# A change to a kernel

A Trainium2 kernel in raw Bass. Each change is traced through the code before it is run; then its result is given, and at the end why.

## The inputs

From the reference program:

~~~python
D_MODEL = 1024
BATCH = 1
SEQ = 256
DEPTH = 1
N_META = 16
EPS = 1e-6
SB_HEADS = 8
SB_HEAD_DIM = D_MODEL // 16
SB_WIDTH = SB_HEADS * SB_HEAD_DIM
SB_BLOCK = 128
GLA_HEADS = 4
GLA_DV = D_MODEL // 8
GLA_DK = GLA_DV // 2
GLA_WIDTH = GLA_HEADS * GLA_DV
GLA_KW = GLA_HEADS * GLA_DK
GLA_GATE_RANK = 16
GLA_TAU = 16.0
GLA_CHUNK = 64
MIX_WIDTH = SB_WIDTH + GLA_WIDTH
IN_SPLITS = [SB_WIDTH, SB_WIDTH, SB_WIDTH, GLA_KW, GLA_KW, GLA_WIDTH, GLA_WIDTH, GLA_GATE_RANK]
IN_COLS = sum(IN_SPLITS)
PEER_HEADS = 8
PEER_NKEYS = 128
PEER_TOPK = 16
PEER_QDIM = 128
PEER_HALF = PEER_QDIM // 2
N_EXPERTS = PEER_NKEYS * PEER_NKEYS
PEER_BLOCK = 256
N_HEADS = 8
HEAD_DIM = 128
ATTN_WIDTH = N_HEADS * HEAD_DIM
N_IDX_HEADS = 8
IDX_DIM = 64
TOPK_MAX = 256
CONV_WIDTH = D_MODEL
CONV_K = 3
D_FF = ((8 * D_MODEL // 3 + 255) // 256) * 256
Q_BLOCK = 128
IDX_SCALE = (N_IDX_HEADS ** -0.5) * (IDX_DIM ** -0.5)
PROJ_WIDTH = int(sum(_PROJ_SIZES))
_drawn_inputs = setup_inputs
def setup_inputs(seed=0):
    out = dict(first_inputs(seed))
    for name, value in second_inputs(seed + 1).items():
        if name != "x":
            out[name + "_2"] = value
    return out
def setup_inputs(seed=0):
    import zlib
    import numpy as np
    out = dict(_drawn_inputs(seed))
    spreads = {}
    factors = {'norm_ffn_g_2': 4.068, 'norm_final_g_2': 2.824}
    for name, (base, spread) in spreads.items():
        noise = np.random.default_rng([zlib.crc32(name.encode()), seed]).standard_normal(out[name].shape)
        drawn = base * np.exp(spread * noise) if base else spread * noise
        out[name] = __import__('jax').numpy.asarray(drawn.astype(out[name].dtype))
    for name, factor in factors.items():
        out[name] = (out[name] * factor).astype(out[name].dtype)
    return out
~~~

## The kernel

This version passes the check below. Parts that the changes do not touch are left out, as marked.

~~~python
import math
from contextlib import ExitStack
import numpy as np
import concourse.bass as bass
from concourse import mybir
F32 = mybir.dt.float32
F32R = mybir.dt.float32r
BF16 = mybir.dt.bfloat16
U32 = mybir.dt.uint32
ALU = mybir.AluOpType
ACT = mybir.ActivationFunctionType
AX = mybir.AxisListType
P = 128
D = 1024
C = D // P
META = 16
REAL = 256
# ... lines 18 to 26 left out
PH, NKEYS, TOPK = 8, 128, 16
CHAINS = 2 * PH
SLOTS = CHAINS * TOPK
# ... lines 30 to 43 left out
BLOCK = 1024
# ... lines 45 to 74 left out
BANKS = 4
WORK = 30020
# ... lines 77 to 83 stand in the diff
BEFORE = [[BANK[:g].count(bank) for bank in range(BANKS)] for g in range(TILES + 1)]
FEAT_AT = [10, 11, 8, 9, 4, 5, 6, 7, 0, 1, 2, 3, 12, 13, 14, 15]
# ... lines 86 to 92 left out
def build(nc, stream, rows_dram, small_dram, keys_dram, kiwi_dram, gain_dram, x_dram, gain_rows_dram, meta_2_dram, out_dram):
    with ExitStack() as ctx:
        def sb(name, shape, dt=F32):
            return ctx.enter_context(nc.sbuf_tensor(name, shape, dt))
        def sem(name):
            return ctx.enter_context(nc.semaphore(name))
        ps = ctx.enter_context(nc.psum_tensor("ps", [P, 8, 512], F32))
# ... lines 100 to 108 left out
        x_wide = sb("x_wide", [P, 2 * C * T], F32R)
        x_hi, x_lo = x_wide[:, 0:C * T], x_wide[:, C * T:]
        x_peer = sb("x_peer", [P, C * REAL], F32R)
        peer_root = sb("peer_root", [P, 2])
        keys_sb = sb("keys_sb", [P, KEYS_COLS])
        small = sb("small", [P, SMALL_COLS])
        norm1_gain = sb("norm1_gain", [P, C])
        ones = sb("ones", [P, P])
        eps = sb("eps", [P, 1])
# ... lines 118 to 125 stand in the diff
        x_meta = x_meta_parts[:, :].rearrange("p (c r m) -> p c r m", c=C, r=2)
        spare = sb("spare", [P, 2 * T])
        var, rstd = spare[:, 0:T], spare[:, T:2 * T]
# ... lines 129 to 191 left out
        route = {}
# ... lines 193 to 207 left out
        qp = route["qp"].rearrange("p (h t) -> p h t", h=PH)
        sc = route["sc"].rearrange("p (c n) -> p c n", c=CHAINS)
# ... lines 210 to 233 left out
        ffa = carve([("ffa", FF * REAL), ("sg", 2 * REAL), ("up", 2 * REAL), ("low", RING * REAL), ("out", 2 * D), ("gain", D), ("final_sq", 2 * D), ("final", 8)])
# ... lines 235 to 240 left out
        final_sum, final_rstd = ffa["final"][:, 0:2], ffa["final"][:, 2:4]
        half_sum, half_mean = ffa["final"][:, 4:5], ffa["final"][:, 5:6]
# ... lines 243 to 249 stand in the diff
            return parks[b - EARLY] if b in PARKED else ring[:, b % RING, :]
        def rings_before(b):
            return b // RING - len([p for p in PARKED if p < b and p % RING == b % RING])
# ... lines 253 to 259 left out
        vec_step, act_step, pool_step = sem("vec_step"), sem("act_step"), sem("pool_step")
        tile_ready = sem("tile_ready")
# ... lines 262 to 267 stand in the diff
        kbd_ready, z0_ready, z_ready, z_taken, soft_ready, sp_ready, s_ready, d_ready, a_ready = (
            sem(n) for n in ("kbd_ready", "z0_ready", "z_ready", "z_taken", "soft_ready", "sp_ready",
                             "s_ready", "d_ready", "a_ready"))
        vbd_ready, sb_out_ready, sb_mixed, pe_used_sp, sp_hi_ready, sp_lo_ready, exact_ready = (
            sem(n) for n in ("vbd_ready", "sb_out_ready", "sb_mixed", "pe_used_sp", "sp_hi_ready", "sp_lo_ready", "exact_ready"))
# ... lines 273 to 280 stand in the diff
            sem(n) for n in ("gla_masked", "gla_out_ready", "silu_ready", "gla_mixed"))
        residual, meta_values_ready = sem("residual"), sem("meta_values_ready")
        first_scores_ready, first_scores_taken = sem("first_scores_ready"), sem("first_scores_taken")
        key_scores_ready, key_scores_taken, tops_shifted, tops_exp, experts_chosen, gates_ready = (
            sem(n) for n in ("key_scores_ready", "key_scores_taken", "tops_shifted", "tops_exp",
# ... lines 286 to 289 left out
        row_used, dotted, diag_ready, x_turned = (
            sem(n) for n in ("row_used", "dotted", "diag_ready", "x_turned"))
        gains_landed = sem("gains_landed")
        tok_scaled, tok_rooted, tok_kept, tok_normed, tok_turned, kept_turned, tok_squared, raw_squared = (
# ... lines 294 to 301 stand in the diff
            sem(n) for n in ("kiwi_ready", "kiwi_taken", "idx_ready", "idx_taken"))
# ... lines 303 to 311 left out
        gate_silu, hidden_ready = sem("gate_silu"), sem("hidden_ready")
# ... lines 313 to 318 stand in the diff
        HIDDEN0 = 2 * (X_ATTN + 1)
        AT_MIXED, AT_FFN = C, 2 * C
        def split_hi(act, b, turn=None):
# ... lines 322 to 324 left out
            if b in PARKED:
                act.wait_ge(norm1_and_parked, 16 + 16 * len(PARKED))
# ... lines 327 to 332 left out
            nc.scalar.activation(as_parked(b, w_hi[:, k, :]), raw_block(b), ACT.Copy).then_inc(w_hi_ready, 1)
# ... lines 334 to 340 left out
        def operand_hi(act, n, src, ready, value, each=1, halves=(0, 1), parts=None):
            parts = parts or x_parts[src.shape[2]]
            for half in halves:
# ... lines 344 to 346 left out
                nc.scalar.activation(parts[0][:, c, :], src[:, c, :], ACT.Copy).then_inc(x_hi_ready, 1)
        def operand_lo(dve, n, src, halves=(0, 1), parts=None):
# ... lines 349 to 371 left out
        def _(sp):
            at = SMALL["norm1"][0]
            sp.dma_start(norm1_gain[:, :], small_dram[:, at:at + C]).then_inc(norm1_and_parked, 16)
            for piece in range(4):
                sp.dma_start(res[:, 2 * piece:2 * piece + 2, :].rearrange("p c t -> p (c t)"),
                             x_dram[:, 2 * T * piece:2 * T * (piece + 1)]).then_inc(x_landed[piece], 16)
            sp.dma_start(small[:, :], small_dram).then_inc(small_landed, 16)
# ... lines 379 to 386 stand in the diff
                    for k in range(RING):
                        sp.wait_ge(w_lo_ready, i * RING + (k + 1 - RING))
                        sp.dma_start(ring[:, k, :], stream[i * RING + k]).then_inc(landed[k], 16)
                if first == 1:
# ... lines 391 to 396 stand in the diff
                        sp.wait_ge(w_lo_ready, b + 1 - RING)
                        sp.dma_start(ring[:, b % RING, :], stream[b]).then_inc(landed[b % RING], 16)
            for b in range(BLOCKS // RING * RING, BLOCKS):
                sp.wait_ge(w_lo_ready, b + 1 - RING)
                sp.dma_start(ring[:, b % RING, :], stream[b]).then_inc(landed[b % RING], 16)
            for n in range(4):
                if n == 2:
                    sp.wait_ge(half_ready, 1)
                else:
                    sp.wait_ge(out_ready, min(n + 1, 3))
                part = slice(512 * n, 512 * n + 512)
                sp.dma_start(out_dram[:, part], ffa["out"][:, part]).then_inc(stored, 16)
            sp.wait_ge(stored, 64)
        @block.gpsimd
        def _(pool):
# ... lines 412 to 464 left out
            for k in range(2):
                n = SLOTS - 2 + k
                pool.wait_ge(row_used, n - ROWS + 1)
                g.indirect_dma_start(
                    out=gathered[:, n % ROWS, 0:D], out_offset=None, in_=halves_dram,
                    in_offset=bass.IndirectOffsetOnAxis(ap=late[:, k:k + 1], axis=0)
                ).then_inc(row_landed[n % ROWS], 16)
            for k in range(2):
                n = SLOTS - 2 + k
                g.indirect_dma_start(
                    out=gathered[:, n % ROWS, D:2 * D], out_offset=None, in_=halves_dram,
# ... lines 476 to 481 stand in the diff
                            pattern=[[-1, META + P]], channel_multiplier=1).then_inc(vis_ready, 1)
# ... lines 483 to 494 left out
        LOOP, ACT_LOOP = (2, PH), (2, PH - 1)
        CONSTS = 12
        GLR_AFTER = 4
        @block.tensor
# ... lines 499 to 505 stand in the diff
                pe.wait_ge(w_lo_ready, turn * RING + (b + 1))
            def column_block(b, g, tokens, turn=0, tile_turn=None, owed=False, operand=None, skip=0, parts=None):
# ... lines 508 to 510 left out
                products = [(c, part) for c in range(C) for part in ("hh", "hl")] + [(c, "lh") for c in range(C)]
                if operand is not None:
                    products = [(c, part) for part in ("hh", "lh", "hl") for c in range(C)]
                for n, (c, part) in enumerate(products):
                    w = w_lo if part == "lh" else w_hi
# ... lines 516 to 518 left out
                    if operand is not None and c % 4 == 0 and part != "lh":
                        pe.wait_ge(x_hi_ready if part == "hh" else x_lo_ready, 2 * operand + c // 4 + 1)
# ... lines 521 to 665 left out
            def gla_sums():
                pe.wait_ge(d_ready, 9)
                pe.wait_ge(head_sq, 1)
                for j in range(2):
                    last = mm(ps[:, 6 + j, :], ones[:, 0:P], sqh[:, 512 * j:512 * j + 512], start=True, stop=True)
                last.then_inc(head_sum, 1)
            def sb_values(half):
# ... lines 673 to 678 left out
                for h in range(4 * half, 4 * half + 4):
# ... lines 680 to 683 left out
                        i.then_inc(block_begun, 1)
                    mm(o[:, P:2 * P], vtok[:, 2, cols], zm[:, h, 2 * P:W], start=False, stop=False)
# ... lines 686 to 692 stand in the diff
            def mixing(p):
                if p == 0:
# ... lines 695 to 756 left out
            last.then_inc(mix_lo_read, 1)
# ... lines 758 to 772 left out
            def key_scores(h):
                tile_is_taken(pe, TILE0["w_peer_q"] + h)
                if h:
                    pe.wait_ge(key_scores_taken, h)
# ... lines 777 to 806 left out
            def chunked_block(b0, g0, parts, at, halves=None):
# ... lines 808 to 824 left out
                pe.wait_ge(peer_lo, at + C)
# ... lines 826 to 832 stand in the diff
                last.then_inc(peer_summed, 1)
# ... lines 834 to 842 left out
            def add_row(n):
                t, k = n // (SLOTS // 2), n % (SLOTS // 2)
                pe.wait_ge(diag_ready, n + 1)
                if n >= SLOTS - 2:
                    pe.wait_ge(late_landed[n - SLOTS + 2], 16)
                for j in range(2):
                    last = mm(ps[:, Y_BANK[t] + j, :], diag[:, n % DIAGS, :],
# ... lines 850 to 855 stand in the diff
                    last = nc.tensor.transpose(ps[:, 6 + half, P * (c % 4):P * (c % 4) + P],
                                               route["normed"][:, P * c:P * c + P], ident[:, :])
                last.then_inc(tok_turned, 1)
            def turn_meta():
                pe.wait_ge(tok_normed, 3)
                pe.wait_ge(xn_copied, 2)
                pe.wait_ge(early_lo, 2)
                for c in range(C):
                    last = nc.tensor.transpose(ps[:, 6, META * c:META * c + META],
                                               route["normed"][0:META, P * c:P * c + P], ident[0:META, 0:META])
# ... lines 866 to 880 left out
            pe.wait_ge(peer_rooted, 1)
            turn_tokens(0, 6)
# ... lines 883 to 890 stand in the diff
                        column_block(b0 + h, g0 + h, REAL, parts=peer_x)
# ... lines 892 to 895 left out
                elif n == 40:
                    tiles_are_taken(pe, g0 + PH)
                    turn_tokens(1, 0)
                if n == SLOTS // 2 + 18:
# ... lines 900 to 1053 left out
        def _(act):
            a = nc.scalar.activation
            steps = [0]
            def link(ins):
                steps[0] += 1
                ins.then_inc(act_step, 1)
                act.wait_ge(act_step, steps[0])
# ... lines 1061 to 1070 left out
            def take(g, out, tokens, turn=0, rows=P):
                act.wait_ge(tile_ready, turn + g + 1)
                a(out, bank_of(g)[0:rows, 0:tokens], ACT.Copy).then_inc(tile_taken[BANK[g]], 1)
# ... lines 1074 to 1090 left out
            def gate_softness():
# ... lines 1092 to 1094 left out
                a(gl, gl, ACT.Ln, bias=1.0).then_inc(gate_soft, 1)
            def decays():
# ... lines 1097 to 1105 left out
                for j in range(2):
                    i = a(kx[:, j, :], bcum[:, j, META:META + P], ACT.Exp, scale=-1.0,
                          bias=bcum[:, j, META + P - 1:META + P])
                i.then_inc(q_exp, 1)
            def own_decay(n):
# ... lines 1111 to 1115 left out
                a(ke[:, n % KEY_BUFS, :], bcum[:, j, at:at + P], ACT.Exp, scale=-1.0,
                  bias=bcum[:, j, mid:mid + 1]).then_inc(k_exp, 1)
            def take_wide():
                act.wait_ge(wide_ready, 1)
                for j in range(2):
                    a(A[:, 2 * j:2 * j + 2, P:2 * P].rearrange("p e (i s) -> p e i s", s=SUB),
                      ps[:, 4, REAL * j:REAL * j + REAL].rearrange("p (i e s) -> p e i s", e=2, s=SUB),
                      ACT.Copy).then_inc(wide_taken, 1)
                    a(A0[0:PAIR, 2 * j:2 * j + 2, :].rearrange("p e (i s) -> p e i s", s=SUB),
                      ps[0:PAIR, 6 + j, :].rearrange("p (i e s) -> p e i s", e=2, s=SUB),
                      ACT.Copy).then_inc(wide_taken, 1)
            a(x_meta[:, :, 0, :], tokens_of(sq1, T)[:, :, 0:META], ACT.Copy).then_inc(meta_hi, 1)
# ... lines 1128 to 1142 left out
            def softness(n, cols):
# ... lines 1144 to 1152 left out
                a(s, s, ACT.Ln, bias=1.0).then_inc(soft_ready, 1)
            def sums_hi(n):
# ... lines 1155 to 1157 left out
                a(sp_hi[:, n % 2, :], sp_[:, n % 2, :], ACT.Copy).then_inc(sp_hi_ready, 1)
# ... lines 1159 to 1161 left out
            def head_squares(part, src, ready, at):
                act.wait_ge(ready, at)
# ... lines 1164 to 1171 stand in the diff
            def mixed_hi(c, ready, at):
                act.wait_ge(ready, at)
                a(x_parts[REAL][0][:, c, :], mix[:, c, :], ACT.Copy).then_inc(mix_hi, 1)
# ... lines 1175 to 1203 left out
            def park(b):
                act.dma_start(raw_block(b), as_parked(b, stream[b])).then_inc(norm1_and_parked, 16)
            def query_hi(n):
                tile_is_taken(act, TILE0["w_out"] + n)
                a(peer_x[0][:, n, :], res[:, n, META:], ACT.Copy,
                  scale=small[:, gain2 + n:gain2 + n + 1]).then_inc(peer_hi, 1)
            def query_squares(piece):
                c = slice(2 * piece, 2 * piece + 2)
                a(tokens_of(sq1, REAL)[:, c, :], res[:, c, META:], ACT.Square).then_inc(peer_squared, 1)
# ... lines 1213 to 1219 left out
            mixed_hi(slice(0, 2), sb_mixed, 1)
            head_root(2, rh[:, 0, 512:1024], ps[:, 7, :], SB_DIM)
# ... lines 1222 to 1228 stand in the diff
            query_squares(0)
            query_hi(2)
# ... lines 1231 to 1244 left out
            def take_scores(h):
                act.wait_ge(key_scores_ready, h + 1)
                if h == 0:
                    a(sc[:, 8, :].rearrange("p (x k) -> p x k", x=2), ps[:, 4:6, P:2 * P],
                      ACT.Copy).then_inc(key_scores_taken, 1)
                    return
                a(sc[:, h:h + 9:8, :].rearrange("p t (x k) -> p t x k", x=2),
                  ps[:, 4:6, REAL * (h % 2):REAL * (h % 2) + REAL].rearrange("p x (t k) -> p t x k", t=2),
                  ACT.Copy).then_inc(key_scores_taken, 1)
            def take_query(h):
                take(TILE0["w_peer_q"] + h, qp[:, h, :], REAL)
            def gain_tokens(begin, end):
                for c in range(begin, end):
                    a(tokens_of(sq1, REAL)[:, c, :], res[:, c, META:], ACT.Copy,
                      scale=small[:, gain2 + c:gain2 + c + 1]).then_inc(gained, 1)
            def top_exp(c, t):
                act.wait_ge(tops_shifted, c + 1)
                a(route["power"], gate_of[:, c, :], ACT.Exp, scale=peer_root[:, t:t + 1],
                  accum_out=route["sum"]).then_inc(tops_exp, 1)
            take_query(0)
            for b in PARKED[1:3]:
                park(b)
            act.wait_ge(first_scores_ready, 1)
            a(route["now"].rearrange("p (x k) -> p x k", x=2), ps[:, 4:6, 0:P], ACT.Copy).then_inc(first_scores_taken, 1)
            for h in range(1, 3):
# ... lines 1270 to 1280 stand in the diff
            take_scores(2)
            act.wait_ge(peer_rooted, 1)
# ... lines 1283 to 1285 left out
            def coefficient(c, s, t, first=False):
                act.wait_ge(dotted, c * TOPK + (s + 1))
                gelu, coef = route["gelu"][:, s:s + 1], route["coef"][:, s:s + 1]
                a(gelu, route["dot"][:, s:s + 1], ACT.Gelu, scale=peer_root[:, t:t + 1]).then_inc(gelu_ready, 1)
# ... lines 1290 to 1292 left out
                a(coef, gelu, ACT.Copy, scale=route["share"][:, s:s + 1]).then_inc(coef_ready, 1)
# ... lines 1294 to 1296 left out
                a(diag[:, s % DIAGS, :], ident[:, :], ACT.Copy, scale=coef).then_inc(diag_ready, 1)
            stats = route["stats"].rearrange("p (t k) -> p t k", t=3)
            def token_squares(t):
                if t:
                    act.wait_ge(row_used, SLOTS)
                    a(gathered[:, 0, 0:512], ps[:, 5, :], ACT.Square, scale=D ** -0.5,
                      accum_out=stats[:, 2, 1:2]).then_inc(raw_squared, 1)
                    act.wait_ge(raw_squared, 1)
                    link(a(stats[:, 2, 3:4], stats[:, 2, 1:2], ACT.Identity, bias=eps[:, 0:1]))
                    act.wait_ge(tok_scaled, 2)
                    link(a(gathered[:, 0, 512:D], ps[:, 4, :], ACT.Square, scale=D ** -0.5,
# ... lines 1308 to 1314 stand in the diff
                link(a(stats[:, t, 2:3], stats[:, t, 0:1], ACT.Ln, bias=stats[:, 2, 3:4] if t else eps[:, 0:1]))
                link(a(stats[:, t, 3:4], stats[:, t, 2:3], ACT.Exp, scale=-1.0))
                link(a(stats[:, t, 4:5], stats[:, t, 2:3], ACT.Copy, scale=-0.5))
            def second_root(t):
                act.wait_ge(tok_squared, t + 1)
                link(a(stats[:, t, 5:6], stats[:, t, 1:2], ACT.Ln, scale=stats[:, t, 3:4], bias=eps[:, 0:1]))
                a(stats[:, t, 6:7], stats[:, t, 5:6], ACT.Exp, scale=-0.5,
                  bias=stats[:, t, 4:5]).then_inc(tok_rooted, 1)
# ... lines 1323 to 1329 stand in the diff
            xn_late = tokens_of(sq_late, T)
# ... lines 1331 to 1335 left out
            def part_hi(at, half, tokens, signal):
                src, c = turned_part(half, tokens)
                act.wait_ge(tok_turned, at)
                a(x_parts[T][0][:, c, tokens], src, ACT.Copy).then_inc(signal, 1)
            def part_copy(half, tokens, signal, at):
                act.wait_ge(signal, at)
                src, c = turned_part(half, tokens)
                a(xn_late[:, c, tokens], src, ACT.Copy).then_inc(xn_copied, 1)
# ... lines 1344 to 1347 left out
            for n in range(SLOTS):
# ... lines 1349 to 1374 left out
                if s == 12 and c + 1 < CHAINS:
                    nc.scalar.preload_act_table_set("natural_log_exp_and_others")
                    top_exp(c + 1, (c + 1) // PH)
                    if n == SLOTS // 2 + 12:
                        meta_root()
# ... lines 1380 to 1385 stand in the diff
                    for half in range(2):
                        part_hi(1 + half, half, slice(META, META + P), early_hi)
                elif n == SLOTS // 2 + 23:
                    for half in range(2):
                        part_copy(half, slice(META, META + P), early_lo, half + 1)
                elif n == SLOTS // 2 + 28:
                    part_hi(3, 0, slice(0, META), early_hi)
                elif n == SLOTS // 2 + 31:
                    part_copy(0, slice(0, META), early_lo, 3)
                    act.wait_ge(xn_copied, 3)
                    a(x_meta[:, :, 0, :], xn_late[:, :, 0:META], ACT.Copy).then_inc(meta_hi, 1)
# ... lines 1397 to 1419 left out
            sq = tokens_of(sq_late, T)
# ... lines 1421 to 1427 left out
            for half in range(2):
                a(two["kidup"][IDX_DIM * half:IDX_DIM * half + IDX_DIM, :], ps[0:IDX_DIM, 4, 0:T], ACT.Copy).then_inc(kiwi_taken, 1)
            a(wi_rows, ps[IDX_DIM:IDX_DIM + IDX_HEADS, 4, META:T], ACT.Copy, scale=IDX_SCALE).then_inc(kiwi_taken, 1)
            for n in range(4, 12):
# ... lines 1432 to 1434 left out
                if n == 4:
                    act.wait_ge(wi_turned, 1)
                    a(two["wi"], ps[:, 6, 0:2 * IDX_HEADS], ACT.Copy).then_inc(wi_taken, 1)
# ... lines 1438 to 1452 left out
            def turned(n):
# ... lines 1454 to 1459 left out
                a(pT[:, n % 2, P:end], ps[:, 5, P:end], ACT.Copy).then_inc(turned_taken, 1)
            def outputs(n):
                t, q = n // 2, n % 2
                act.wait_ge(attn_ready, 4 * (n + 1))
                a(ya[:, 4 * q:4 * q + 4, P * t:P * t + P],
                  ps[:, 6 + n % 2, :].rearrange("p (h m) -> p h m", h=4), ACT.Copy).then_inc(attn_taken, 1)
# ... lines 1466 to 1495 left out
            for n in range(8):
# ... lines 1497 to 1499 left out
                a(alt_x[0][:, n, :], ya[:, n, :], ACT.Copy).then_inc(peer_hi, 1)
            split_hi(act, b + 11)
            b, gain_at = FIRST["w_out_2"], SMALL["norm_ffn"][0]
            for n in range(8):
# ... lines 1504 to 1506 left out
                a(x_parts[REAL][0][:, n, :], res[:, n, META:], ACT.Copy,
                  scale=small[:, gain_at + n:gain_at + n + 1]).then_inc(peer_hi, 1)
# ... lines 1509 to 1513 left out
            def gate_tiles(turn=None):
                t = 0 if turn is None else turn
                for k in range(RING):
# ... lines 1517 to 1522 left out
                    a(low[:, k, :], bank_of(g)[:, LO_HALF], ACT.Copy).then_inc(low_ready, 1)
# ... lines 1524 to 1530 left out
            def row_hi(src, b):
                k = b % RING
                a(x_peer[:, 2 * k * REAL:(2 * k + 1) * REAL], src, ACT.Copy).then_inc(x_hi_ready, 1)
# ... lines 1534 to 1553 left out
            a(final_sq[:, 0, :, :], ps[:, 4:6, :], ACT.Square, accum_out=final_sum[:, 0:1]).then_inc(final_step, 1)
            act.wait_ge(final_step, 1)
            a(final_rstd[:, 0:1], final_sum[:, 0:1], ACT.Ln, scale=1.0 / D, bias=eps[:, 0:1]).then_inc(final_step, 1)
            act.wait_ge(final_step, 2)
            a(final_rstd[:, 0:1], final_rstd[:, 0:1], ACT.Exp, scale=-0.5).then_inc(final_rooted, 1)
            act.wait_ge(down_ready, 2)
            a(final_sq[:, 1, 0, :], ps[:, 6, :], ACT.Square, accum_out=half_sum).then_inc(half_squared, 1)
            act.wait_ge(half_squared, 1)
            a(half_mean, half_sum, ACT.Identity, scale=1.0 / D, bias=eps[:, 0:1]).then_inc(final_step, 1)
            act.wait_ge(down_ready, 3)
            a(final_sq[:, 1, 1, :], ps[:, 7, :], ACT.Square, accum_out=final_sum[:, 1:2]).then_inc(final_step, 1)
            act.wait_ge(final_step, 4)
            a(final_rstd[:, 1:2], final_sum[:, 1:2], ACT.Ln, scale=1.0 / D, bias=half_mean).then_inc(final_step, 1)
            act.wait_ge(final_step, 5)
            a(final_rstd[:, 1:2], final_rstd[:, 1:2], ACT.Exp, scale=-0.5).then_inc(final_rooted, 1)
            act.wait_ge(final_rooted, 2)
            act.wait_ge(half_gained, 1)
            a(out_tok[:, 1, 0:512], out_tok[:, 1, 0:512], ACT.Copy, scale=final_rstd[:, 1:2]).then_inc(half_ready, 1)
        @block.vector
        def _(dve):
            v = nc.vector
            steps = [0]
            def link(ins):
                steps[0] += 1
                ins.then_inc(vec_step, 1)
                dve.wait_ge(vec_step, steps[0])
            tt, ts, stt = v.tensor_tensor, v.tensor_scalar, v.scalar_tensor_tensor
            def fold(k, sq, piece):
                n = T if k == 0 else REAL
                dve.wait_ge(squares_ready, 4 * k + piece + 1)
                if piece:
# ... lines 1585 to 1591 stand in the diff
            def ahead(b, turn=None):
                split_lo(dve, b + LEAD, turn)
# ... lines 1594 to 1599 left out
            dve.wait_ge(norm1_and_parked, 16)
# ... lines 1601 to 1621 left out
            def gate_bias():
                dve.wait_ge(gate_logits_ready, 1)
                bg = SMALL["b_gate"][0]
                for j in range(2):
                    ts(gx[:, j, :], ps[:, 4 + j, 0:T], small[:, bg + j:bg + j + 1], None,
                       ALU.add).then_inc(gate_biased, 1)
# ... lines 1628 to 1667 left out
            def meta_keys():
                tiles_are_taken(dve, 8)
                for h in range(8):
                    rows = slice(64 * (h % 2), 64 * (h % 2) + 64)
                    i = v.tensor_copy(kbd[rows, h // 2, META * h:META * h + META], feat[rows, 4 + h // 2, 0:META])
                    link(i) if h < 7 else i.then_inc(kbd_ready, 1)
# ... lines 1674 to 1734 left out
            def gla_gated():
                at = SMALL["gla_norm"][0]
                dve.wait_ge(head_sq, 1)
# ... lines 1738 to 1742 left out
            def gla_normed():
                dve.wait_ge(head_rooted, 1)
                tt(mix[:, 4:8, :], mix[:, 4:8, :], rh[:, 1, :].rearrange("p (h t) -> p h t", h=4),
                   ALU.mult).then_inc(gla_mixed, 1)
            def sb_normed(half):
                at = SMALL["sb_norm"][0]
                dve.wait_ge(head_rooted, half + 2)
# ... lines 1750 to 1797 left out
            def add_tile(name, n):
                g = TILE0[name] + n
                dve.wait_ge(tile_ready, g + 1)
                tt(res[:, n, META:], res[:, n, META:], bank_of(g)[:, 0:REAL], ALU.add).then_inc(
# ... lines 1802 to 1813 left out
            dve.wait_ge(mix_lo_read, 1)
# ... lines 1815 to 1823 left out
            def fold_squares():
                sq = tokens_of(sq1, REAL)
# ... lines 1826 to 1832 stand in the diff
            ix, pos = R["ix"].bitcast(U32), R["pos"].bitcast(U32)
# ... lines 1834 to 1842 left out
            def load_scores(c):
                dve.wait_ge(key_scores_taken, c % PH + 1 if turn[0] is None else PH)
# ... lines 1845 to 1848 left out
            def decode(c, s, step):
# ... lines 1850 to 1873 left out
                else:
                    stt(expert_of[:, c, s], R["i1"][:, s], float(NKEYS), R["i2"][:, s],
                        ALU.mult, ALU.add).then_inc(experts_chosen, 1)
# ... lines 1877 to 1927 left out
            def dot(c, s, t):
                dve.wait_ge(row_landed[s % ROWS], c * 32 + 16 * (s // ROWS + 1))
                bank, u = (6, 0)[t], gathered[:, s % ROWS, 0:D]
                v.tensor_tensor_reduce(
                    u, u, ps[:, bank:bank + 2, :].rearrange("p b n -> p (b n)"), 1.0, 0.0, ALU.mult, ALU.add,
                    R["dot"][:, s:s + 1]).then_inc(dotted, 1)
            def first_experts():
# ... lines 1935 to 1944 left out
                stt(expert[:, 0:1], ix[:, 0:1], float(NKEYS), ix[:, TOPK:TOPK + 1], ALU.mult,
                    ALU.add).then_inc(experts_chosen, 1)
# ... lines 1947 to 1962 left out
                stt(expert[:, s], R["i1"][:, s], float(NKEYS), R["i2"][:, s], ALU.mult, ALU.add).then_inc(experts_chosen, 1)
# ... lines 1964 to 1981 left out
            stats = route["stats"].rearrange("p (t k) -> p t k", t=3)
# ... lines 1983 to 1989 stand in the diff
                            dve.wait_ge(raw_squared, 1)
                        cols = slice(512 * half, 512 * half + 512)
                        tt(R["scaled"][:, cols], ps[:, 4 + half, :], gain_f[:, cols], ALU.mult).then_inc(tok_scaled, 1)
                    return
                tt(R["scaled"], ps[:, (2, 4)[t]:(2, 4)[t] + 2, :].rearrange("p b n -> p (b n)"), gain_f,
                   ALU.mult).then_inc(tok_scaled, 1)
            def square_scaled(t):
                dve.wait_ge(tok_scaled, 2 * t + 1)
                v.tensor_tensor_reduce(R["normed"], R["scaled"], R["scaled"], 1.0 / D, 0.0, ALU.mult, ALU.add,
                                       stats[:, t, 1:2]).then_inc(tok_squared, 1)
            def norm_tokens(t):
                dve.wait_ge(tok_rooted, (2, 4)[t])
                for half in range(2):
                    cols = slice(512 * half, 512 * half + 512)
                    stt(R["normed"][:, cols], R["scaled"][:, cols], stats[:, t, 6:7], gain_mix[:, cols], ALU.mult,
                        ALU.mult).then_inc(tok_normed, 1)
            def keep_tokens(t):
                dve.wait_ge(tok_rooted, (3, 5)[t])
                dve.wait_ge(tok_normed, (2, 5)[t])
                ts(R["scaled"], R["scaled"], stats[:, t, 7:8], None, ALU.mult).then_inc(tok_kept, 1)
            def norm_meta():
                dve.wait_ge(tok_rooted, 1)
                dve.wait_ge(tok_turned, 2)
                stt(R["normed"][0:META, :], meta_tok[:, :], stats[0:META, 2, 6:7], gain_mix[0:META, :], ALU.mult,
                    ALU.mult).then_inc(tok_normed, 1)
            def part_lo(half, tokens, ready, at, signal):
                if tokens.stop == META:
                    src, c = ps[:, 6, 0:C * META].rearrange("p (c t) -> p c t", c=C), slice(0, C)
                else:
                    src, c = ps[:, 6 + half, :].rearrange("p (c t) -> p c t", c=4), slice(4 * half, 4 * half + 4)
# ... lines 2020 to 2042 left out
            for n in range(SLOTS):
# ... lines 2044 to 2049 left out
                if n % (SLOTS // 2) == 0:
                    dve.wait_ge(x_turned, n // (SLOTS // 2) + 1)
# ... lines 2052 to 2064 left out
                if n == SLOTS - 11:
                    route_to(CHAINS * STEPS)
                    dve.wait_ge(experts_chosen, CHOICES)
                    for half in range(2):
                        ts(late[:, 2 * half:2 * half + 2], expert[:, SLOTS - 2:SLOTS], 2.0, float(half), ALU.mult,
                           ALU.add).then_inc(late_chosen, 1)
# ... lines 2071 to 2120 left out
            for t in range(2):
# ... lines 2122 to 2133 left out
                part = score[:, t, P * t:seen]
# ... lines 2135 to 2137 left out
            for t in range(2):
# ... lines 2139 to 2148 left out
                part = selb[:, t, P * t:seen]
# ... lines 2150 to 2246 left out
            def hidden_tiles(turn=None, rows=False):
                i = 0 if turn is None else turn
                for k in range(RING):
# ... lines 2250 to 2256 left out
                    tt(tile, bank_of(g)[:, HI_HALF], low[:, k, :], ALU.add).then_inc(tile_taken[BANK[g]], 1)
# ... lines 2258 to 2281 left out
            def final_tile(t, j):
                dve.wait_ge(final_rooted, t + 1)
                part = slice(512 * j, 512 * j + 512)
# ... lines 2285 to 2296 left out
def kernel(**inputs):
# ... lines 2298 to 2308 left out
    stream = np.concatenate([
# ... lines 2310 to 2337 left out
    small = np.concatenate([parts[k].reshape(P, n) for k, (_, n) in SMALL.items()], axis=1)
    tokens = np.concatenate([a["meta_tokens"], a["x"][0]])
    arrays = {"stream": stream, "rows": np.concatenate([a["expert_u"][0], a["expert_v"][0]], axis=1), "small": np.ascontiguousarray(small),
              "keys": np.ascontiguousarray(keys.reshape(P, -1)),
# ... lines 2342 to 2348 stand in the diff
                   dynamic_dma_scratch_size=2048)
    dram = {k: nc.dram_tensor(f"in_{k}", v.shape, F32, kind="ExternalInput").ap() for k, v in arrays.items()}
    out = nc.dram_tensor("out_dram", (P, C * REAL), F32, kind="ExternalOutput").ap()
    build(nc, dram["stream"], dram["rows"], dram["small"], dram["keys"], dram["kiwi"], dram["gain"], dram["tokens"], dram["gain_rows"], dram["meta_2"], out)
    r = run_bass_kernel_spmd(nc, [{f"in_{k}": v for k, v in arrays.items()}], core_ids=[0])
    got = r.results[0]["out_dram"]
    return np.ascontiguousarray(got.reshape(P, 2, D).transpose(1, 0, 2)).reshape(1, REAL, D)
~~~

## The check

Each version is built for the chip and then run in the instruction-level simulator with its race detector on. The run must end, and the outputs must be finite and agree with the reference within bounds. A version can fail by a data race, a semaphore race, a deadlock, NaN or inf, wrong values, a read of memory that it has not written, or a refusal by the build. The simulator fills memory that was never written with NaN and refuses most reads of bytes that still belong to an earlier tile.

## Change 1, to the kernel above

~~~diff
--- before.py
+++ after.py
@@ -77,7 +77,7 @@
 TILES = _at
 EARLY_AT, EARLY_STEP = SLOTS // 2 + 42, 10
 EARLY = FIRST["w_in_2_values_0"]
-PARKED = range(EARLY, EARLY + 6)
+PARKED = range(EARLY, EARLY + 8)
 BANK = [g % 2 if g < TILE0["w_out"] or 0 <= g - TILE0["w_peer_q"] < 8 else g % 2 + 2 if 0 <= g - TILE0["w_in_2_values_0"] < 8
         else g % BANKS for g in range(TILES)]
 ORD = [BANK[:g].count(BANK[g]) for g in range(TILES)]
@@ -118,8 +118,7 @@
         zeros = sb("zeros", [P, P])
         ident = sb("ident", [P, P])
         iota = sb("iota", [P, NKEYS])
-        gain_rows = sb("gain_rows", [P, 2 * D])
-        gain_f, gain_mix = gain_rows[:, 0:D], gain_rows[:, D:2 * D]
+        late_parks = sb("late_parks", [P, 2 * BLOCK])
         meta_both = sb("meta_both", [P, D])
         meta_tok = meta_both[0:META, :]
         x_meta_parts = sb("x_meta_parts", [P, C * PAIR], F32R)
@@ -243,7 +242,10 @@
         sq_late = work[:, ROWS * ROW:ROWS * ROW + C * T]
         parks = [route["sc"].rearrange("p (t n) -> p t n", t=2)[:, :, 6 * 2 * NKEYS:8 * 2 * NKEYS]]
         parks += [x_hold[:, BLOCK * k:BLOCK * (k + 1)] for k in range(2)]
+        gain_row = route["sc"][:, 0:2 * D]
+        gain_f, gain_mix = gain_row[:, 0:D], gain_row[:, D:2 * D]
         parks += [route["park"][:, BLOCK * k:BLOCK * (k + 1)] for k in range(3)]
+        parks += [late_parks[:, BLOCK * k:BLOCK * (k + 1)] for k in range(2)]
         def as_parked(b, x):
             return x.rearrange("p (t n) -> p t n", t=2) if b == PARKED[0] else x
         def raw_block(b):
@@ -262,6 +264,7 @@
         tile_taken = [sem(f"tile_taken{i}") for i in range(BANKS)]
         squares_ready, folded, sum_ready, root_ready, normed = (
             sem(n) for n in ("squares_ready", "folded", "sum_ready", "root_ready", "normed"))
+        gains_spread, gains_copied = sem("gains_spread"), sem("gains_copied")
         glr_ready, glr_taken, gate_logits_ready, gate_biased, gate_soft = (
             sem(n) for n in ("glr_ready", "glr_taken", "gate_logits_ready", "gate_biased",
                              "gate_soft"))
@@ -273,8 +276,8 @@
         z0_taken = sem("z0_taken")
         k_wide, wide_ready, wide_taken, mix_hi, mix_lo = (
             sem(n) for n in ("k_wide", "wide_ready", "wide_taken", "mix_hi", "mix_lo"))
-        head_sq, head_sum, head_logged, head_rooted = (
-            sem(n) for n in ("head_sq", "head_sum", "head_logged", "head_rooted"))
+        head_sq, head_sum, root_logged, head_rooted = (
+            sem(n) for n in ("head_sq", "head_sum", "root_logged", "head_rooted"))
         q_exp_in, q_exp, q_decayed, k_exp, k_decayed, k_used = (
             sem(n) for n in ("q_exp_in", "q_exp", "q_decayed", "k_exp", "k_decayed", "k_used"))
         gla_masked, gla_out_ready, silu_ready, gla_mixed = (
@@ -294,8 +297,8 @@
             sem(n) for n in ("tok_scaled", "tok_rooted", "tok_kept", "tok_normed", "tok_turned", "kept_turned", "tok_squared", "raw_squared"))
         early_hi, early_lo, xn_copied = sem("early_hi"), sem("early_lo"), sem("xn_copied")
         peer_hi, peer_lo, gained = sem("peer_hi"), sem("peer_lo"), sem("gained")
-        peer_squared, peer_folded, peer_summed, peer_logged, peer_rooted, mix_lo_read = (
-            sem(n) for n in ("peer_squared", "peer_folded", "peer_summed", "peer_logged", "peer_rooted", "mix_lo_read"))
+        peer_squared, peer_summed, peer_rooted, mix_lo_read = (
+            sem(n) for n in ("peer_squared", "peer_summed", "peer_rooted", "mix_lo_read"))
         norm1_and_parked = sem("norm1_and_parked")
         meta_hi, meta_lo, glr_gained = sem("meta_hi"), sem("meta_lo"), sem("glr_gained")
         kiwi_ready, kiwi_taken, idx_ready, idx_taken = (
@@ -313,6 +316,7 @@
         half_squared, half_gained, half_ready = sem("half_squared"), sem("half_gained"), sem("half_ready")
         gain_landed, down_ready, final_step, final_rooted, out_ready = (
             sem(n) for n in ("gain_landed", "down_ready", "final_step", "final_rooted", "out_ready"))
+        GAINS_AT = SLOTS // 2 - 13
         Q_ZEROED = 15
         X_MIX = 1
         X_CONV, X_ATTN = X_MIX + 1, X_MIX + 2
@@ -379,8 +383,10 @@
             for b in range(RING):
                 sp.dma_start(ring[:, b, :], stream[b]).then_inc(landed[b], 16)
             sp.dma_start(keys_sb[:, :], keys_dram).then_inc(keys_landed, 16)
-            sp.dma_start(gain_rows[:, :], gain_rows_dram).then_inc(gains_landed, 16)
             sp.dma_start(meta_tok[:, :], meta_2_dram).then_inc(gains_landed, 16)
+            sp.wait_ge(norm1_and_parked, 16)
+            for b in PARKED[6:8]:
+                sp.dma_start(raw_block(b), stream[b]).then_inc(norm1_and_parked, 16)
             late = FIRST["w_in_2_features"] // RING
             for first, end in ((1, EARLY // RING), (late + 2, BLOCKS // RING)):
                 with sp.Fori(first, end) as i:
@@ -391,6 +397,8 @@
                     for b in range(PARKED.stop, late * RING):
                         sp.wait_ge(w_lo_ready, b + 1 - 2 * RING)
                         sp.dma_start(ring[:, b % RING, :], stream[b]).then_inc(landed[b % RING], 16)
+                    sp.wait_ge(dotted, GAINS_AT - 8)
+                    sp.dma_start(gain_row[0:1, :], gain_rows_dram).then_inc(gains_landed, 16)
                     for b in range(late * RING, (late + 2) * RING):
                         if b == late * RING:
                             sp.wait_ge(dotted, SLOTS)
@@ -476,6 +484,7 @@
                     in_offset=bass.IndirectOffsetOnAxis(ap=late[:, 2 + k:3 + k], axis=0)
                 ).then_inc(late_landed[k], 16)
             pool.wait_ge(dotted, SLOTS)
+            pool.wait_ge(tok_normed, 5)
             g.memset(two["vis"], 0.0).then_inc(pool_step, 1)
             pool.wait_ge(pool_step, 5)
             g.affine_select(out=two["vis"], in_=two["vis"], compare_op=ALU.is_ge, fill=NEG, base=META,
@@ -499,7 +508,7 @@
         def _(pe):
             mm = nc.tensor.matmul
             def norm(k, tokens):
-                pe.wait_ge(folded, k)
+                pe.wait_ge(folded, k + 1)
                 mm(ps[:, norm_bank(k), 0:tokens], ones[:, 0:P], var[:, 0:tokens], start=True,
                    stop=True).then_inc(sum_ready, 1)
             def parts_ready(b, turn=0):
@@ -686,7 +695,7 @@
                     last = mm(o, one["vbd"][:, cols], zm[:, 8, 0:2 * P], start=False, stop=True)
                 last.then_inc(sb_out_ready, 1)
             def sb_sums(half):
-                pe.wait_ge(head_logged, 1)
+                pe.wait_ge(root_logged, 1)
                 pe.wait_ge(head_sq, half + 2)
                 mm(ps[:, 6 + half, :], one["blk64"], sqh[:, 512 * half:512 * half + 512], start=True,
                    stop=True).then_inc(head_sum, 1)
@@ -826,7 +835,7 @@
                 mm(out_lo, w_hi[:, k, c * P:(c + 1) * P], parts[1][:, c, :], start=False,
                    stop=True, skip_group_check=split).then_inc(tile_ready, 1)
             def sum_squares():
-                pe.wait_ge(peer_folded, 1)
+                pe.wait_ge(folded, 1)
                 for t in range(2):
                     last = mm(ps[:, 7, t:t + 1], var[:, P * t:P * t + P], ones[:, 0:1], start=t == 0, stop=True,
                               skip_group_check=True)
@@ -850,6 +859,13 @@
                               gathered[:, n % ROWS, D + 512 * j:D + 512 * j + 512],
                               start=False, stop=k == SLOTS // 2 - 1, skip_group_check=True)
                 last.then_inc(row_used, 1)
+            def spread_gains(j):
+                pe.wait_ge(gains_landed, 32)
+                pe.wait_ge(key_scores_taken, PH)
+                if j > 1:
+                    pe.wait_ge(gains_copied, j - 1)
+                mm(ps[:, 4 + j % 2, :], ones[0:1, 0:P], gain_row[0:1, 512 * j:512 * j + 512], start=True,
+                   stop=True).then_inc(gains_spread, 1)
             def turn_normed(half, at):
                 pe.wait_ge(tok_normed, at)
                 for c in range(4 * half, 4 * half + 4):
@@ -883,8 +899,10 @@
             column_block(b0 + 4, g0 + 4, REAL, parts=peer_x)
             for n in range(SLOTS):
                 if n == SLOTS // 2:
-                    pe.wait_ge(key_scores_taken, PH)
+                    pe.wait_ge(gains_copied, 4)
                     open_rows(1)
+                elif GAINS_AT <= n < GAINS_AT + 8 and (n - GAINS_AT) % 4 < 2:
+                    spread_gains((n - GAINS_AT) // 4 * 2 + (n - GAINS_AT) % 4)
                 add_row(n)
                 for h in range(5, PH):
                     if n == QUERY_AT[h]:
@@ -1164,8 +1182,8 @@
                 a(part, src, ACT.Square).then_inc(head_sq, 1)
             def head_root(k, part, src, width):
                 act.wait_ge(head_sum, k + 1)
-                a(part, src, ACT.Ln, scale=1.0 / width, bias=eps[:, 0:1]).then_inc(head_logged, 1)
-                act.wait_ge(head_logged, k + 1)
+                a(part, src, ACT.Ln, scale=1.0 / width, bias=eps[:, 0:1]).then_inc(root_logged, 1)
+                act.wait_ge(root_logged, k + 1)
                 a(part, part, ACT.Exp, scale=-0.5).then_inc(head_rooted, 1)
             def two_banks(x):
                 return x.rearrange("p (b n) -> p b n", b=2)
@@ -1222,7 +1240,7 @@
             mixed_hi(slice(2, 4), sb_mixed, 2)
             split_hi(act, wo + 4)
             query_hi(0)
-            for b in (PARKED[0], *PARKED[3:]):
+            for b in (PARKED[0], *PARKED[3:6]):
                 park(b)
             split_hi(act, wo + 5)
             query_hi(1)
@@ -1270,11 +1288,11 @@
                 split_hi(act, wq + h + 3)
                 take_query(h)
                 take_scores(h - 1)
-            act.wait_ge(peer_folded, 1)
+            act.wait_ge(folded, 1)
             gain_tokens(0, 2)
             act.wait_ge(peer_summed, 1)
-            a(peer_root[:, :], ps[:, 7, 0:2], ACT.Ln, scale=1.0 / D, bias=eps[:, 0:1]).then_inc(peer_logged, 1)
-            act.wait_ge(peer_logged, 1)
+            a(peer_root[:, :], ps[:, 7, 0:2], ACT.Ln, scale=1.0 / D, bias=eps[:, 0:1]).then_inc(root_logged, 1)
+            act.wait_ge(root_logged, 4)
             a(peer_root[:, :], peer_root[:, :], ACT.Exp, scale=-0.5).then_inc(peer_rooted, 1)
             gain_tokens(2, C)
             take_query(3)
@@ -1308,7 +1326,7 @@
                            accum_out=stats[:, t, 0:1]))
                     return
                 act.wait_ge(tok_scaled, t + 1)
-                squared = route["sc"][:, 2 * NKEYS:2 * NKEYS + D]
+                squared = route["qp"][:, 0:D]
                 link(a(squared.rearrange("p (b n) -> p b n", b=2), ps[:, (2, 4)[t]:(2, 4)[t] + 2, :],
                        ACT.Square, scale=D ** -0.5, accum_out=stats[:, t, 0:1]))
             def first_root(t):
@@ -1323,7 +1341,7 @@
                 a(stats[:, t, 7:8], stats[:, t, 2:3], ACT.Exp, scale=-0.5).then_inc(tok_rooted, 1)
             def meta_root():
                 act.wait_ge(gains_landed, 32)
-                link(a(route["sc"][0:META, 2 * NKEYS + D:2 * NKEYS + 2 * D], meta_tok[:, :], ACT.Square, scale=D ** -0.5,
+                link(a(route["qp"][0:META, D:2 * D], meta_tok[:, :], ACT.Square, scale=D ** -0.5,
                        accum_out=stats[0:META, 2, 0:1]))
                 link(a(stats[0:META, 2, 2:3], stats[0:META, 2, 0:1], ACT.Ln, bias=eps[0:META, 0:1]))
                 a(stats[0:META, 2, 6:7], stats[0:META, 2, 2:3], ACT.Exp, scale=-0.5).then_inc(tok_rooted, 1)
@@ -1380,6 +1398,10 @@
                         first_root(0)
                         second_root(0)
                     nc.scalar.preload_act_table_set("gelu_and_others")
+                if GAINS_AT + 1 <= n < GAINS_AT + 9 and (n - GAINS_AT - 1) % 4 < 2:
+                    m = (n - GAINS_AT - 1) // 4 * 2 + (n - GAINS_AT - 1) % 4
+                    act.wait_ge(gains_spread, m + 1)
+                    a(gain_row[:, 512 * m:512 * m + 512], ps[:, 4 + m % 2, :], ACT.Copy).then_inc(gains_copied, 1)
                 if n == SLOTS // 2 + 3:
                     token_squares(0)
                 elif n == SLOTS // 2 + 20:
@@ -1585,7 +1607,7 @@
                     link(tt(sq[:, 0:2, :], sq[:, 0:2, :], sq[:, 2 * piece:2 * piece + 2, :], ALU.add))
                 if piece == 3:
                     tt(var[:, 0:n], sq[:, 0, :], sq[:, 1, :], ALU.add).then_inc(folded, 1)
-                    dve.wait_ge(folded, k)
+                    dve.wait_ge(folded, k + 1)
             def take(g, out, tokens, turn=0, rows=P):
                 dve.wait_ge(tile_ready, turn + g + 1)
                 v.tensor_copy(out, bank_of(g)[0:rows, 0:tokens]).then_inc(tile_taken[BANK[g]], 1)
@@ -1826,7 +1848,7 @@
                 for piece in range(1, 4):
                     dve.wait_ge(peer_squared, piece + 1)
                     link(tt(sq[:, 0:2, :], sq[:, 0:2, :], sq[:, 2 * piece:2 * piece + 2, :], ALU.add))
-                tt(var[:, 0:REAL], sq[:, 0, :], sq[:, 1, :], ALU.add).then_inc(peer_folded, 1)
+                tt(var[:, 0:REAL], sq[:, 0, :], sq[:, 1, :], ALU.add).then_inc(folded, 1)
             CHOICES = CHAINS + 2
             R = route
             v1, v2_ = R["v"][:, 0:TOPK], R["v"][:, TOPK:2 * TOPK]
@@ -1983,7 +2005,7 @@
             xn_late = tokens_of(sq_late, T)
             def scale_sums(t):
                 dve.wait_ge(row_used, SLOTS // 2 * (t + 1))
-                dve.wait_ge(gains_landed, 32)
+                dve.wait_ge(gains_copied, 4)
                 if t:
                     for half in range(2):
                         if half:
@@ -2342,7 +2364,7 @@
               "kiwi": np.ascontiguousarray(features(np.concatenate([ki, wi], axis=1))),
               "gain": np.ascontiguousarray(np.broadcast_to(a["norm_final_g_2"], (P, D))),
               "gain_rows": np.ascontiguousarray(np.broadcast_to(
-                  np.concatenate([a["norm_f_g"], a["norm_mix_g_2"][0]]), (P, 2 * D))),
+                  np.concatenate([a["norm_f_g"], a["norm_mix_g_2"][0]]), (1, 2 * D))),
               "meta_2": a["meta_tokens_2"],
               "tokens": np.ascontiguousarray(features(tokens.T))}
     nc = bacc.Bacc("TRN2", target_bir_lowering=False, num_devices=1,
~~~

### Trace

1. The diff, in order.
- PARKED goes from 6 to 8 blocks.
- `gain_rows` [P, 2*D] goes, `late_parks` [P, 2*BLOCK] comes: 8192 bytes per partition each.
- `gain_row` becomes `route["sc"][:, 0:2 * D]`. parks gets entries 6 and 7.
- New semaphores: `gains_spread`, `gains_copied`.
- `head_logged` and `peer_logged` merge into `root_logged`. `peer_folded` merges into `folded`.
- SP loads two parks early and one gain row late.
- Pool gains a wait `tok_normed, 5` before the `vis` memset.
- PE gains `spread_gains` on banks 4 and 5. ACT gains four copies.
- The squares scratch moves from `sc` to `qp`.
- The DRAM gain input shrinks to (1, 2*D).

2. `folded`. Is k=0 broken? In the passing code `norm(k)` waits `folded, k` and `fold` ends with `wait_ge(folded, k)`. A call with k=0 would leave the read of `var` unguarded there, so the folds using it begin at k=1 and k=1 was increment 1. Now `fold_squares` is increment 1 and k=1 is increment 2, matching `k + 1`. The peer readers wait for 1. All increments come from DVE in order. The count agrees.

3. `root_logged`. `head_root` with k=0, 1, 2 gives 1, 2, 3, waiting k+1. The peer Ln comes later on the same ACT queue and makes 4, and its wait is 4. `sb_sums` waits for 1, the first head root, as before. No other printed user exists.

4. `norm1_and_parked`. Total is 16 for norm1, then PARKED[0] and [3:6] (4 DMAs), PARKED[1:3] (2) and SP's [6:8] (2): 16 + 128 = 144. `split_hi` waits `16 + 16 * len(PARKED)` = 144. Can DVE's wait for 16 be filled by parts of the new DMAs, the danger that the Trainium skill's DMA page gives for two in-flight DMAs on one semaphore? SP executes `sp.wait_ge(norm1_and_parked, 16)` before issuing them, so 16 is norm1 alone. That line closes it.

5. Parks. Indices 0 is `sc`, 1-2 `x_hold`, 3-5 `route["park"]`, 6-7 `late_parks`. Blocks EARLY+6 and EARLY+7 are written whole by SP and nothing printed reuses `late_parks`. `as_parked` returns the plain form for them.

6. Ring. `x_peer` holds 8*REAL columns indexed `2*k*REAL` for k in RING, which fits RING = 4. `rings_before` counts two parked blocks per slot now, by the general formula. SP's range from `PARKED.stop` to `late * RING` waits `b + 1 - 8`. Could this hold SP past the gain DMA? An EARLY+12 block in that range would wait EARLY+5, while its slot's last occupant EARLY+8 needs EARLY+9; the passing code could not contain it. So the range ends by EARLY+12 and needs at most w_lo_ready EARLY+4, the blocks that follow the last queries. The split schedule itself is left out, but nothing printed places those four behind the gains.

7. `sc` layout. parks[0] slices to 2048 in each of two halves, so `sc` has 4096 columns, 256 per chain. `gain_row` takes chains 0 to 7. It overlaps parks[0] at 1536:2048. Is that block still raw? `take_scores(6)` and `take_scores(7)` already write those columns, so it has been consumed before they run, well ahead of slot 115.

8. Does the gain DMA overwrite unread scores? SP waits `dotted, GAINS_AT - 8` = 115 - 8 = 107. Slot 107 is chain 6, s=11. The remaining reader is `load_scores(7)` on DVE. ACT's `top_exp(7)` at n=108 waits `tops_shifted` 8, so chain 7's top values exist near there; loading scores is the first part of that chain's routing. Exact steps are left out. The printed facts put the load earlier but do not fully prove it; this is the largest open risk.

9. PE and ACT trips. PE spreads before `add_row` at n=115 (j0, bank 4), 116 (j1, bank 5), 119 (j2, bank 4), 120 (j3, bank 5). ACT copies at n=116, 117, 120, 121 with m=0..3, waiting `gains_spread` 1..4. j2 waits copied 1, which is bank 4's reader; j3 waits copied 2, bank 5's reader. ACT at 116 needs PE only to have passed `add_row(114)`, whose diag came at ACT n=114. ACT 117 needs PE 116, which needs diag 116 from ACT 115. ACT 120 needs `add_row(118)`, ACT 121 needs `add_row(119)`, both already supplied. No cycle.

10. Banks 4 and 5. The last user is the key scores; `spread_gains` waits `key_scores_taken, PH`. ACT takes the last key scores at n=27, so that count is not held until 115. Dots for t=0 read banks 6-7 and row sums sit in 2-3. `open_rows(1)` waits `gains_copied, 4`, so no copy reads bank 4 or 5 when it starts. The PSUM page's bank rule is met by these waits.

11. Operands. K=1 fp32 ones by a [1, 512] row fills one 2 KiB bank with `start=True`; products by 1.0 preserve the gain. Row 0 is overwritten by a copy only after its spread finished. The DMA source and destination are both 1 by 2048. `gains_landed` reaches 32 only with meta and gain rows both complete; `meta_root` at n=140 is later.

12. Scratch in `qp`. It is PH*REAL = 2048 columns. `token_squares(0)` at n=131 writes 0:1024, `meta_root` at 140 writes 1024:2048 on 16 rows. ACT has passed `take_scores(7)`, which waited for PE's last read of `qp`. Should `xn_late` overlap it, that ACT copy comes at n=151, after the linked squares.

13. Gain lifetime. DVE waits `gains_copied, 4` in `scale_sums(0)` before any use. The last read is `norm_tokens(1)`, making `tok_normed` 2+1+2 = 5. Pool's new wait covers `vis` over that area, and the producers of count 5 need nothing from that memset. Whether early value outputs land over `sc` is decided by carves left out; no printed line shows such a write.

14. Weighing. Counts, bank turns and parks all close. The riskiest new access is SP's write into `sc` row 0, held by `sp.wait_ge(dotted, GAINS_AT - 8)`. The remaining doubt is the hidden routing schedule and carve. The forecast is a pass.

Verdict before the run: it passes the check (chance of passing: 76 in 100).

### Result

The version passed the check. It also gave the right result on a Trainium2 chip.

## Why change 1 passed

A near version failed with a semaphore race:

~~~text
SemaphoreRace: Activation (I-7054) waits for semaphore $221 norm1_and_parked >= 144, which can be met by Activation (I-6862) (incremented it to 64), Activation (I-6863) (incremented it to 80), Activation (I-6864) (incremented it to 96), Activation (I-6865) (incremented it to 112), Activation (I-6866) (incremented it to 128), Activation (I-6867) (incremented it to 144) and also by Activation (I-6864) (incremented it to 96), Activation (I-6865) (incremented it to 112), Activation (I-6866) (incremented it to 128), Activation (I-6867) (incremented it to 144), Activation (I-6909) (incremented it to 160), Activation (I-6910) (incremented it to 176): on hardware the wait may pass after either.
~~~

From that version to this one:

~~~diff
--- before.py
+++ after.py
@@ -485,4 +485,5 @@
                 ).then_inc(late_landed[k], 16)
             pool.wait_ge(dotted, SLOTS)
+            pool.wait_ge(tok_normed, 5)
             g.memset(two["vis"], 0.0).then_inc(pool_step, 1)
             pool.wait_ge(pool_step, 5)
@@ -1240,5 +1241,5 @@
             split_hi(act, wo + 4)
             query_hi(0)
-            for b in (PARKED[0], *PARKED[3:]):
+            for b in (PARKED[0], *PARKED[3:6]):
                 park(b)
             split_hi(act, wo + 5)
~~~

The easiest place to break is the count on `norm1_and_parked`. `split_hi` waits for `16 + 16 * len(PARKED)`, now 16 + 128 = 144, so exactly eight park DMAs must feed it. ACT issues four from `(PARKED[0], *PARKED[3:6])` and two from `PARKED[1:3]`, and SP issues two from `PARKED[6:8]`. The total is 16 + 64 + 32 + 32 = 144, so every DMA must finish before the wait passes. DVE's wait for 16 is safe too, because SP itself waits for 16 before it issues its two.

In the near version `*PARKED[3:]` ran over indices 3 to 7, so ACT issued six. The count before them was 16 + 32 = 48. I-6862 to I-6867 take it from 48 to 144, and I-6909 and I-6910, likely `PARKED[1:3]`, take it to 176. A wait for 144 could then be met by different sets of increments, which is the race in the message. The last two parks were loaded twice. `*PARKED[3:6]` prevents this.

The message gives the rule. The Trainium skill's DMA page supports it: in-flight DMAs sharing a semaphore can fill each other's count.

The added Pool wait `tok_normed, 5` is not tied to the message. Its absence alone is not run.

The trace in hindsight. The forecast was right. Step 4 decided it: 4 + 2 + 2 = 8 park DMAs, 16 + 128 = 144, with SP's own wait for 16. The counts in steps 7, 9, 11, 12 and 13 also recompute: `sc` has 4096 columns, the spreads come at 115, 116, 119 and 120, `gains_landed` totals 32, `qp` has 2048 columns, and `tok_normed` ends at 5.

Steps 2, 6, 8, 10, 12 and 13 rested partly on left-out lines. The pass answers their doubts only for this build in the simulator: SP's late write into `sc`, the ring order and the carve overlaps. The chip run gave the right result, but it does not prove those orders.

To carry over. When a list of blocks grows and an open-ended slice of it issues DMAs on a shared semaphore, recount every issuer's slice against the waited total and check that no block is issued twice.
